# A change to a kernel

A Trainium2 kernel in Tile for eight cores. Each change is traced through the code before it is run; then its result is given, and at the end why.

## The inputs

From the reference program:

~~~python
D_MODEL = 1024
BATCH = 1
SEQ = 128
DEPTH = 2
DEC_BATCH = 1
DEC_SEQ = 1024
PAST_LEN = 256
GRID_W = 64
N_MIXERS = 2
N_HYENA = (DEPTH + 1) // 2
N_MLA = DEPTH // 2
EPS = 1e-6
HY_WIDTH = D_MODEL
SHORT_CONV = 3
FILTER_BANDS = 16
FILTER_EMB = 1 + 2 * FILTER_BANDS
FILTER_HIDDEN = 64
FAST_DECAY_PCT = 0.3
SLOW_DECAY_PCT = 1.5
DECAY_TARGET = 1e-2
N_HEADS = 16
Q_LORA = 384
KV_LORA = 256
QK_NOPE = 64
QK_ROPE = 32
V_HEAD = 64
ROPE_THETA = 10000.0
Q_BLOCK = 128
MLA_IN = Q_LORA + KV_LORA + QK_ROPE + N_HEADS * V_HEAD
kernel_name = 'hybrid_hyena_mla_diffusion_step'
_drawn_inputs = setup_float32
def setup_float32(seed: int = 0) -> dict:
    key = jax.random.key(0)
    ks = iter(jax.random.split(key, 40))
    f32 = jnp.float32
    def nrm(shape, s=1.0):
        return jax.random.normal(next(ks), shape, f32) * s
    D = D_MODEL
    return {
        'x_prompt': nrm((BATCH, SEQ, D)),
        'x_sample': nrm((DEC_BATCH, DEC_SEQ, D)),
        'cache_ckv': nrm((DEC_BATCH, N_MLA, PAST_LEN, KV_LORA)),
        'cache_kpe': nrm((DEC_BATCH, N_MLA, PAST_LEN, QK_ROPE)),
        'c': nrm((DEC_BATCH, D)),
        'c_ctx': nrm((D,)),
        'norm_w': 1.0 + nrm((DEPTH, D), 0.02),
        'ada_w': nrm((DEPTH, D, 3 * D), 0.5 * D ** -0.5),
        'ada_b': nrm((DEPTH, 3 * D), 0.02),
        'hy_w_in': nrm((N_HYENA, D, 4 * HY_WIDTH), D ** -0.5),
        'hy_conv_w': nrm((N_HYENA, SHORT_CONV, 3 * HY_WIDTH), 0.5),
        'hy_conv_b': nrm((N_HYENA, 3 * HY_WIDTH), 0.02),
        'hy_f_w1': nrm((N_HYENA, FILTER_EMB, FILTER_HIDDEN), FILTER_EMB ** -0.5),
        'hy_f_b1': nrm((N_HYENA, FILTER_HIDDEN), 0.02),
        'hy_f_freq': 1.0 + nrm((N_HYENA, FILTER_HIDDEN), 0.1),
        'hy_f_w2': nrm((N_HYENA, FILTER_HIDDEN, FILTER_HIDDEN), FILTER_HIDDEN ** -0.5),
        'hy_f_b2': nrm((N_HYENA, FILTER_HIDDEN), 0.02),
        'hy_f_w3': nrm((N_HYENA, FILTER_HIDDEN, 2 * HY_WIDTH), FILTER_HIDDEN ** -0.5),
        'hy_f_bias': nrm((N_HYENA, HY_WIDTH), 0.1),
        'hy_w_out': nrm((N_HYENA, HY_WIDTH, D), HY_WIDTH ** -0.5),
        'mla_w_in': nrm((N_MLA, D, MLA_IN), D ** -0.5),
        'mla_q_norm': 1.0 + nrm((N_MLA, Q_LORA), 0.02),
        'mla_w_qb': nrm((N_MLA, Q_LORA, N_HEADS * (QK_NOPE + QK_ROPE)), Q_LORA ** -0.5),
        'mla_kv_norm': 1.0 + nrm((N_MLA, KV_LORA), 0.02),
        'mla_w_kvb': nrm((N_MLA, KV_LORA, N_HEADS * (QK_NOPE + V_HEAD)), KV_LORA ** -0.5),
        'mla_w_o': nrm((N_MLA, N_HEADS * V_HEAD, D), (N_HEADS * V_HEAD) ** -0.5),
        'final_norm': 1.0 + nrm((D,), 0.02),
    }
def setup_float32(seed=0):
    import zlib
    import numpy as np
    out = dict(_drawn_inputs(seed))
    spreads = {}
    factors = {'cache_ckv': 8.0,
     'cache_kpe': 8.0,
     'norm_w': 2.977,
     'hy_conv_b': 8.0,
     'hy_f_b1': 8.0,
     'hy_f_freq': 8.0,
     'hy_f_b2': 8.0,
     'hy_f_bias': 3.347,
     'mla_q_norm': 8.0,
     'mla_kv_norm': 7.321,
     'final_norm': 7.588}
    for name, (base, spread) in spreads.items():
        noise = np.random.default_rng([zlib.crc32(name.encode()), seed]).standard_normal(out[name].shape)
        drawn = base * np.exp(spread * noise) if base else spread * noise
        out[name] = __import__('jax').numpy.asarray(drawn.astype(out[name].dtype))
    for name, factor in factors.items():
        out[name] = (out[name] * factor).astype(out[name].dtype)
    return out
def setup_inputs():
    return {k: jnp.asarray(v).astype(jnp.bfloat16) for k, v in setup_float32(0).items()}
~~~

## The kernel

This version passes the check below. Parts that the changes do not touch are left out, as marked.

~~~python
import math
import ml_dtypes
import numpy as np
import concourse.bass as bass
from concourse import mybir
from concourse.kernels.custom_comms.operand import get_peer_info
from concourse.libnrt import PhysicalAddress, logical_to_physical_core_id
from concourse.kernels.custom_comms.mesh import tile_mesh_allgather_device, tile_mesh_alltoall_device
AF = mybir.ActivationFunctionType
ALU = mybir.AluOpType
AX = mybir.AxisListType
BF = mybir.dt.bfloat16
H = mybir.dt.float16
F32 = mybir.dt.float32
G8 = [list(range(8))]
# ... lines 16 to 27 left out
def _consts():
# ... lines 29 to 47 left out
    P = np.stack(
        [
            np.cos(angp(k)) / 16.0,
            np.sin(angp(ks)) / 16.0,
            (np.cos(angp(k)) * wp).T,
            (np.sin(angp(ks)) * wp).T,
# ... lines 54 to 60 left out
    ex = np.zeros((128, 128))
    ex[:, 0] = (-1.0) ** t
    ex[0, :] = (-1.0) ** k
    P = np.concatenate([P, ex[None]])
# ... lines 65 to 67 left out
    def feats(L):
        f32 = np.float32
        tt = np.linspace(0.0, 1.0, L, dtype=f32)[:, None]
        w = (f32(2.0 * math.pi / L) * np.arange(L, dtype=f32))[:, None]
        bands = np.linspace(1e-4, 15, 16, dtype=f32)[None, :]
        z = np.concatenate([tt, np.cos(bands * w), -np.sin(bands * w)], axis=-1).astype(np.float32)
        return z.T
    z = np.concatenate([feats(1024), feats(128)], axis=1)
    z0 = z.astype(bf16)
    z1 = (z - z0.astype(np.float32)).astype(bf16)
    z2 = (z - z0.astype(np.float32) - z1.astype(np.float32)).astype(bf16)
    c["ZF"] = np.concatenate([z0, z1, z2], axis=0)
    mx = math.log(1e-2) / 0.3
    mn = math.log(1e-2) / 1.5
    d = np.abs(np.linspace(mn, mx, 1024, dtype=np.float32)).reshape(8, 128)
    tt = np.concatenate([np.linspace(0.0, 1.0, 1024, dtype=np.float32), np.linspace(0.0, 1.0, 128, dtype=np.float32)])
    c["DC"] = np.exp(-tt[None, None, :] * d[:, :, None]).astype(np.float16)
    inv = (10000.0 ** (-np.arange(0, 16, 2, dtype=np.float32) / 16.0)).astype(np.float32)
    tok = np.arange(1024)
    ar = (tok // 64)[:, None] * inv
# ... lines 88 to 96 stand in the diff
        own[r, :, :, 16:80] = cs[:, :, r * 64 : r * 64 + 64].transpose(1, 0, 2)
        own[r, :, :, 80:144] = cs[:, :, 512 + r * 64 : 576 + r * 64].transpose(1, 0, 2)
    c["CO"] = own
    return c
def kernel(tc, ins, outs):
    nc = tc.nc
    V, S, T, P = nc.vector, nc.scalar, nc.tensor, nc.gpsimd
    C = {k: nc.inline_tensor(v, name="cst" + k) for k, v in _consts().items()}
    pid = nc.partition_id()
# ... lines 106 to 109 left out
    with tc.sbuf_pool(name="main", bufs=1) as sb:
        def tl(shape, dt, name):
            return sb.tile(shape, dt, name=name)
        s1cm = tc.sbuf_pool(name="ph1", bufs=1)
# ... lines 114 to 119 left out
        IH = tl([128, 128], H, "IH")
# ... lines 121 to 132 left out
        wkv = tl([128, 2, 256], BF, "wkv")
# ... lines 134 to 138 left out
        def late_loads():
            for t_ in range(2):
                nc.sync.dma_start(
                    out=coT[64 + 32 * t_ : 96 + 32 * t_], in_=C["CO"][bass.ds(pid, 1), :, t_, :].rearrange("a p t -> (a p) t")
                )
            nc.sync.dma_start(out=wqb[:], in_=ins["mla_w_qb"][0].rearrange("(k p) n -> p k n", p=128))
            nc.sync.dma_start(out=wkv[:], in_=ins["mla_w_kvb"][0].rearrange("(k p) n -> p k n", p=128))
            nc.sync.dma_start(out=cck[:], in_=ins["cache_ckv"][0, 0].rearrange("(a p) d -> p a d", p=128))
            nc.sync.dma_start(out=ckp[:], in_=ins["cache_kpe"][0, 0].rearrange("(a p) d -> p a d", p=128))
        def tab(nm):
            t_ = s1.tile([128, 4, 4, 512], H, name=nm, tag="tab", bufs=2)
            nc.sync.dma_start(out=t_[:], in_=C[nm][:])
            return t_
# ... lines 152 to 174 left out
        ident = IH[:]
# ... lines 176 to 194 left out
        with tc.psum_pool(name="ps1", bufs=8) as ps:
            def pb(shape, dt, name):
                return ps.tile(shape, dt, name=name, tag="b")
            pv = pb([128, 38], BF, "pv")
            T.transpose(pv[:], small[:], identb[0:38, 0:38])
            V.tensor_copy(out=IH[:], in_=identb)
            V.tensor_copy(out=vecs[:, 0:38], in_=pv[:])
            sc = tl([128, 8, 2], H, "sc")
            S.activation(
                sc[:].rearrange("p k c -> p c k"), vecs[:, 0:16].rearrange("p (c k) -> p c k", c=2), AF.Silu
            )
            def ada_mine(l):
                pa = pb([128, 3, 2], F32, "pa")
                for b in range(3):
                    for k in range(8):
                        T.matmul(
                            pa[:, b, :], lhsT=adaw[l][:, k, b * 128 : (b + 1) * 128], rhs=sc[:, k, :],
# ... lines 212 to 215 left out
                V.tensor_tensor(out=am[:], in0=pa[:], in1=ab.unsqueeze(2).to_broadcast([128, 3, 2]), op=ALU.add)
# ... lines 217 to 222 left out
            def ada_mods(l):
                agv = ag[l][:].rearrange("p r (b c) -> p r b c", b=3)
                for cnd in range(2):
# ... lines 226 to 228 left out
                    V.scalar_tensor_tensor(
                        out=A[:, l, cnd, :], in0=mods[:, l, cnd, 8:16], scalar=1.0,
                        in1=vecs[:, rows["nw"] + 8 * l : rows["nw"] + 8 * l + 8], op0=ALU.add, op1=ALU.mult,
# ... lines 232 to 247 left out
            def sq(i):
                src, n_ = own[i]
                jk = s1.tile([128, 1024], BF, name="jk", bufs=1)
                S.activation(
                    jk[0:n_, 0:512], src[:, 0:512], AF.Square, scale=1.0 / 32, accum_out=ss[0:n_, 2 * i : 2 * i + 1]
# ... lines 253 to 257 left out
                P.tensor_scalar(
                    rr[0:n_, i : i + 1], ss[0:n_, 2 * i : 2 * i + 1], ss[0:n_, 2 * i + 1 : 2 * i + 2], EPS,
                    op0=ALU.add, op1=ALU.add,
                )
                P.tensor_tensor(out=rr[0:n_, i : i + 1], in0=rr[0:n_, i : i + 1], in1=mhalf[0:n_], op=ALU.pow)
            def nt(i):
                src, n_ = own[i]
                xh = s1.tile([80, 1024], H, name="xh", tag="xh", bufs=2)
                V.tensor_scalar(xh[0:n_], src[:], rr[0:n_, i : i + 1], None, op0=ALU.mult)
                px = pb([128, 8, 80], H, "px")
                for k in range(8):
                    T.transpose(px[:, k, 0:n_], xh[0:n_, k * 128 : (k + 1) * 128], ident[0:n_, 0:n_])
# ... lines 270 to 276 left out
            def warm(n_):
                p = pb([128, 512], F32, "pf")
                for _ in range(n_):
                    T.matmul(p[:], lhsT=win[:, 0, 2, :], rhs=win[:, 0:4, 2, :], start=True, stop=True)
# ... lines 281 to 335 left out
            n0 = cc.remote_dma_broadcast_einops(f3(hg[0]), f2(hm[0]), remote_sem=cc.sems[1], repeat=pat)
# ... lines 337 to 414 left out
            cc.wait_inc(cc.sems[1], n0, acquire=[f3(hg[0])])
# ... lines 416 to 451 left out
            for i in range(6):
                V.tensor_scalar(dg[:, i, :], ident, nrm[:, i : i + 1], None, op0=ALU.mult)
# ... lines 454 to 457 left out
            for a in range(2):
                V.tensor_tensor(
                    out=uv[:, a, :], in0=z[:, 0:512], in1=z[:, 1023:511:-1], op=(ALU.add, ALU.subtract)[a]
# ... lines 461 to 463 left out
            TI = [s1.tile([128, 2, 4, 512], H, name="TI%d" % i, tag="hg%d" % w) for i, w in enumerate((80, 64))]
# ... lines 465 to 469 left out
            for i in range(4):
                p = pb([128, 4, 128], F32, "pf")
                for j in range(4):
                    cs_ = slice(j * 128, (j + 1) * 128)
# ... lines 474 to 479 left out
                S.copy(out=ffT[:, i], in_=p[:])
# ... lines 481 to 491 left out
            S.copy(out=e512[0:1], in_=pe[:])
# ... lines 493 to 495 left out
            def spectrum(gs):
                for g, src, par, ri, edge in gs:
                    p = pb([128, 4, 128], F32, "pf")
                    for i in range(4):
                        for kt in range(4):
                            T.matmul(
                                p[:, i, :], lhsT=TH[:, g, kt, i * 128 : (i + 1) * 128], rhs=ffT[:, src, kt, :],
                                start=(kt == 0), stop=(kt == 3 and edge is None),
                            )
                        if edge is not None:
                            T.matmul(p[:, i, :], lhsT=PT[:, 8, :], rhs=e512[:, edge, :], start=False, stop=True)
                    S.copy(out=HH[:, par, ri], in_=p[:])
# ... lines 508 to 510 left out
            for kt in range(4):
                T.matmul(p[:], lhsT=altc, rhs=ffT[:, 0, kt, :], start=(kt == 0), stop=False)
# ... lines 513 to 516 left out
            for i in range(2):
                p = pb([128, 4, 128], H, "pf")
                for j in range(4):
                    T.transpose(p[:, j, :], uv[:, i, j * 128 : (j + 1) * 128], ident)
# ... lines 521 to 523 left out
            T.transpose(p[:], z[:, 1026:1154], ident)
# ... lines 525 to 529 left out
            S.copy(out=Hp[:, 0:2, :], in_=p[:])
# ... lines 531 to 536 left out
            m1 = s1.tile([128, 2, 512], H, name="m1", tag="xh", bufs=2)
            m2 = s1.tile([128, 2, 512], H, name="m2", tag="xh", bufs=2)
            def forward(g, src, par, ri):
                p = pb([128, 4, 128], F32, "pf")
                for i in range(4):
                    for kt in range(4):
                        T.matmul(
                            p[:, i, :], lhsT=TF[:, g, kt, i * 128 : (i + 1) * 128], rhs=uvT[:, src, kt, :],
                            start=(kt == 0), stop=(kt == 3),
                        )
                S.copy(out=ZZ[:, par, ri, :], in_=p[:].rearrange("p i c -> p (i c)"))
            def product(par):
# ... lines 549 to 555 left out
                V.tensor_tensor(out=yv[:, 1, :], in0=m1[:, 1, :], in1=m2[:, 0, :], op=ALU.add)
# ... lines 557 to 562 left out
            S.copy(out=Zp[:], in_=pz[:])
# ... lines 564 to 569 left out
            P.tensor_tensor(out=Yp[:, 1, :], in0=Yp[:, 2, :], in1=Yp[:, 3, :], op=ALU.add)
# ... lines 571 to 580 left out
            pP = [pb([128, 256], F32, "pf") for _ in range(2)]
# ... lines 582 to 591 left out
            hv = [slice(256 * a, 256 * a + 256) for a in range(2)]
            for j in range(2):
                inv(pQ, slice(0, 512), ((1, 1), (0, 2)), j)
                if j:
                    S.copy(out=Qs[:], in_=pQ[:])
                for a in range(2):
                    inv(pP[a], hv[a], ((0, 0), (1, 3)), j)
            for a in range(2):
                cs_ = hv[a]
                for h in range(2):
                    t0 = 256 * a if h == 0 else 256 - 256 * a
                    r0 = t0 // 64
                    yo = yy[:, 0, cs_] if h == 0 else yy[:, 1, ::-1][:, cs_]
                    V.tensor_tensor(out=yo, in0=pP[a][:], in1=Qs[:, cs_], op=(ALU.add, ALU.subtract)[h])
                    V.tensor_tensor(
                        out=snd[:, r0 : r0 + 4, 16 + 64 * h : 80 + 64 * h],
# ... lines 608 to 610 left out
            warm(7)
# ... lines 612 to 619 left out
            def mkbig(i, l, c0, cp):
                for cnd, o, w in ((1, 0, 16), (0, 16, 128)):
                    src = A[:, 1, cnd, :] if c0 is None else mods[:, l, cnd, c0 : c0 + 8]
                    cp(
                        out=big[:, i, :, o : o + w], in_=src.unsqueeze(2).to_broadcast([128, 8, w])
                    )
            shq = tl([128, 8, 2], H, "shq")
            V.tensor_copy(out=shq[:].rearrange("p k c -> p c k"), in_=mods[:, 1, :, 0:8])
            mkbig(0, 0, 16, V.tensor_copy), mkbig(1, 1, None, V.tensor_copy), mkbig(3, 1, 16, S.copy)
        s1cm.__exit__(None, None, None)
        latecm = tc.sbuf_pool(name="late", bufs=1)
        late = latecm.__enter__()
# ... lines 632 to 641 stand in the diff
        kvg = tl2([128, 8, 3, 144], H, "kvg")
        qg = tl2([128, 8, 3, 144], H, "qg")
        sg2 = tl2([128, 8, 144], H, "sg2")
        groups = ((0, 80), (80, 64))
        gb = tl2([80, 1024], H, "gb")
        gall = tl2([128, 1024], H, "gall")
        x1t = tl2([80, 1024], H, "x1t")
        K = tl2([128, 2, 1408], H, "K")
        Q = tl2([128, 2, 1152], H, "Q")
# ... lines 651 to 658 stand in the diff
        cc = cccm.__enter__()
        minek = tl2([128, 3, 144], H, "minek")
        P.memset(minek[:, 2, :], 0.0)
# ... lines 662 to 668 stand in the diff
        )
        wqs = tl2([128, 3, 192], H, "wqs")
# ... lines 671 to 687 stand in the diff
        s2 = s2cm.__enter__()
        pvcm = tc.psum_pool(name="psv", bufs=1)
        psv = pvcm.__enter__()
        pscm = tc.psum_pool(name="ps2", bufs=1)
        ps = pscm.__enter__()
        nv = [0]
        def pb(shape, dt, name, tag="s"):
            if tag[0] == "v":
                if tag == "v":
                    nv[0] += 1
                    tag = "va" if nv[0] % 2 else "vb"
                return psv.tile(shape, dt, name=name, tag=tag, bufs=1)
            tag = tag if tag in ("lo", "hi") else "s"
            return ps.tile(shape, dt, name=name, tag=tag, bufs=6 if tag == "s" else 3)
        def relayout(name):
            nonlocal pscm, ps
            pscm.__exit__(None, None, None)
# ... lines 705 to 713 stand in the diff
                T.transpose(p[:, d, a * 128 : (a + 1) * 128], cck[:, a, d * 128 : (d + 1) * 128], identb)
        V.tensor_copy(out=cT[:], in_=p[:])
        p = pb([128, 256], BF, "pt")
        for a in range(2):
# ... lines 718 to 723 stand in the diff
            for k in range(8):
                T.matmul(
                    pbq[:, i, :] if i < 5 else pbq[64:128, i, :], lhsT=lw[i](k) if i < 5 else wrk[:, k, :],
                    rhs=shq[:, k, :], start=(k == 0), stop=(k == 7),
                )
        bq = s2.tile([128, 6, 144], F32, name="bq", tag="tg")
        for r_, sl in ((slice(0, 128), slice(0, 5)), (slice(64, 128), slice(5, 6))):
            for cnd, o, w in ((1, 0, 16), (0, 16, 128)):
                S.copy(
# ... lines 733 to 735 left out
        warm(1)
        xa = s2.tile([128, 8, 144], H, name="xa")
        sq = s2.tile([128, 8, 144], BF, name="sq")
# ... lines 739 to 742 left out
        def grow(dst, o, w, h):
            p = pb([128, 4, 128], F32, "po", "s")
            for j in range(4):
                T.matmul(p[0:w, j, :], lhsT=big[:, 3, 4 * h + j, o : o + w], rhs=ident, start=True, stop=True)
            return lambda: S.copy(out=dst[:, h * 512 : (h + 1) * 512], in_=p[0:w].rearrange("p j c -> p (j c)"))
        def xrow():
            p = pb([128, 8, 128], H, "po", "s")
            for k in range(8):
                T.transpose(p[0:80, k, :], x1T[:, k, 0:80], ident)
            return lambda: S.copy(out=x1t[:], in_=p[0:80].rearrange("p k c -> p (k c)"))
        for mp in range(4):
            p = pb([128, 2, 144], F32, "po", "x")
            ms = slice(2 * mp, 2 * mp + 2)
# ... lines 756 to 763 left out
            xg = s2.tile([128, 2, 144], H, name="xg", bufs=2)
            V.tensor_tensor(out=xg[:], in0=p[:], in1=big[:, 0, ms, :], op=ALU.mult)
            V.tensor_tensor(out=x1T[:, ms, :], in0=xg[:], in1=xoT[:, ms, :], op=ALU.add)
# ... lines 767 to 769 left out
            if mp == 1:
                mkbig(2, 1, 0, S.copy)
# ... lines 772 to 785 left out
        def rstd(out, p, n):
            S.activation(out, p, AF.Ln, scale=1.0 / n, bias=epsc[:])
            S.activation(out, out, AF.Exp, scale=-0.5)
        r1 = s2.tile([128, 144], F32, name="r1")
        r1b = s2.tile([128, 144], H, name="r1b")
        rstd(r1[:], pss[:], 1024)
        lat = {}
        def lat_fin(key, p, i0, nt):
            t_ = lat[key] = s2.tile([128, nt, 144], F32, name="l" + key, tag="gg" if key == "kn" else "lqn")
            V.tensor_tensor(out=t_[:], in0=p[:], in1=r1[:].unsqueeze(1).to_broadcast([128, nt, 144]), op=ALU.mult)
            V.tensor_tensor(out=t_[:], in0=t_[:], in1=bq[:, i0 : i0 + nt, :], op=ALU.add)
            sq_ = s2.tile([128, nt, 144], BF, name="sq" + key)
            S.activation(sq_[:], t_[:], AF.Square)
            return sq_
        S.copy(out=r1b[:], in_=r1[:])
        sqq = lat_fin("qn", plq, 0, 3)
        sqk = lat_fin("kn", plk, 3, 2)
        h2h = [s2.tile([128, 4, 144], H, name="h2%d" % hf) for hf in range(2)]
        def h2_(hf, E_):
            ms = slice(4 * hf, 4 * hf + 4)
            E_.tensor_tensor(
                out=h2h[hf][:], in0=xa[:, ms, :], in1=r1b[:].unsqueeze(1).to_broadcast([128, 4, 144]), op=ALU.mult
            )
            E_.tensor_tensor(out=h2h[hf][:], in0=h2h[hf][:], in1=big[:, 2, ms, :], op=ALU.add)
        h2_(0, P)
        def gate(mp, tag="x"):
            p = pb([128, 2, 144], F32, "po", tag)
            for i in range(2):
                m = 2 * mp + i
                mm(p[:, i, :], lambda k: wmg[:, k, m * 128 : (m + 1) * 128])
            return lambda: S.copy(out=gg[:, 2 * mp : 2 * mp + 2, :], in_=p[:])
        def gate_max():
            P.tensor_scalar(tg[:], gg[:], -80.0, None, op0=ALU.max)
        def gate_fin(i):
            hv = slice(4 * (i % 2), 4 * (i % 2) + 4)
            if i < 6:
                kw = dict(bias=1.0) if i // 2 == 1 else dict(scale=-1.0)
                S.activation(tg[:, hv], tg[:, hv], AF.Ln if i // 2 == 1 else AF.Exp, **kw)
            else:
                P.tensor_tensor(out=sg2[:], in0=tg[:], in1=gg[:], op=ALU.mult)
        mineq = s2.tile([128, 3, 144], H, name="mineq")
# ... lines 827 to 829 left out
        if True:
            def lat_r(key, sq_, nt):
# ... lines 832 to 834 left out
                r = s2.tile([128, 144], F32, name="r" + key)
# ... lines 836 to 838 left out
            kr = s2.tile([128, 144], F32, name="kr")
            V.tensor_tensor(out=kr[64:128], in0=plr[64:128], in1=r1[64:128], op=ALU.mult)
            V.tensor_tensor(out=kr[64:128], in0=kr[64:128], in1=bq[64:128, 5, :], op=ALU.add)
            k1 = s2.tile([128, 144], F32, name="k1")
# ... lines 843 to 846 left out
            n1 = cc.remote_dma_broadcast_einops(f3(qg), f2(mineq), remote_sem=cc.sems[1], repeat="R p f -> S p R f")
            V.tensor_copy(out=minek[64:96, 2, :], in_=k1[96:128])
            V.tensor_tensor(out=minek[64:96, 2, :], in0=k1[64:96], in1=minek[64:96, 2, :], op=ALU.add)
# ... lines 850 to 854 left out
            n0 = cc.remote_dma_broadcast_einops(f3(kvg), f2(minek), remote_sem=cc.sems[0], repeat="R p f -> S p R f")
            h2_(1, V)
            gg = s2.tile([128, 8, 144], F32, name="gg", tag="gg")
            tg = s2.tile([128, 8, 144], F32, name="tg", tag="tg")
            grow(gb, 0, 80, 1)(), xrow()()
            warm(7)
            gate(0)()
            cc.wait_inc(cc.sems[1], n1, acquire=[f3(qg)])
            cc.wait_inc(cc.sems[0], n0, acquire=[f3(kvg)])
        cccm.__exit__(None, None, None)
        ya1 = tl2([64, 8, 1024], BF, "ya1")
        for t_ in (wo[0:1, 0, 0:1], fnb[0:1, 0:1]):
            V.tensor_copy(out=t_, in_=minek[0:1, 1, 0:1])
        nc.sync.dma_start(out=wo[:], in_=ins["mla_w_o"][0].rearrange("(k p) n -> p k n", p=128))
        nc.sync.dma_start(out=fnb[:], in_=ins["final_norm"][:].partition_broadcast(128))
        wog = late.tile([128, 8, 1024], H, name="wog", tag="wmg")
        def fold(*ks):
            for k in ks:
                P.tensor_tensor(out=wog[:, k, :], in0=wo[:, k, :], in1=gall[:], op=ALU.mult)
# ... lines 874 to 902 stand in the diff
            E_.tensor_copy(
                out=K[p0 : p0 + 32, h, 0:1024].rearrange("p (r t) -> p r t", r=8), in_=kvg[64:96, :, 2, 16:144]
            )
            if h:
                for g in range(2):
# ... lines 908 to 965 stand in the diff
        def score(i):
            p = sco[i] = ps.tile([128, 1536], F32, name="sc", tag="sc", bufs=2)
            if tiles[i] is None:
                for h in range(2):
                    lo, hi = KQ[h]
                    T.matmul(
                        p[:, 128 * h : 128 * h + 128], lhsT=Q[lo:hi, h, 1024:1152], rhs=K[lo:hi, h, 1280:1408],
                        start=True, stop=True,
                    )
                return
            h, qt = tiles[i]
            lo, hi = KQ[h]
            for k0, kw in KEYS:
                T.matmul(
                    p[:, k0 : k0 + kw], lhsT=Q[lo:hi, h, qt * 128 : (qt + 1) * 128], rhs=K[lo:hi, h, k0 : k0 + kw],
                    start=True, stop=True,
                )
        def soft(i):
            c = col(i)
            e = eS[:, i % 3, :]
            p = sco[i]
            if tiles[i] is None:
                V.tensor_reduce(nm[:, c : c + 2], p[:, 0:256].rearrange("p (n w) -> p n w", n=2), AX.X, ALU.min)
                for j in range(2):
                    cs = slice(128 * j, 128 * j + 128)
                    S.activation(e[:, cs], p[:, cs], AF.Exp, scale=-1.0, bias=nm[:, c + j : c + j + 1])
            else:
                V.tensor_reduce(nm[:, c : c + 1], p[:, 0:1280], AX.X, ALU.min)
                S.activation(e[:], p[:, 0:1280], AF.Exp, scale=-1.0, bias=nm[:, c : c + 1])
            nb = 10 if tiles[i] else 2
            if i < BYDMA:
# ... lines 997 to 1006 stand in the diff
            S.activation(den[n0 : n0 + 64, 0:qw], po[d0 : d0 + 64, c0 : c0 + qw], AF.Ln)
            S.activation(den[n0 : n0 + 64, 0:qw], den[n0 : n0 + 64, 0:qw], AF.Exp, scale=-1.0)
            late_v.append(lambda: norm_v(po, den, c0, h, q0, qw))
        late_v = []
        def norm_v(po, den, c0, h, q0, qw):
            n0 = 0 if h == 0 else 64
            if q0 == 1024:
                dst = o2[0][:, :, 0:16]
# ... lines 1015 to 1019 left out
            V.tensor_tensor(
                out=dst[n0 : n0 + 64], in0=po[n0 : n0 + 64, c0 : c0 + qw].rearrange("p (r t) -> p r t", r=nr),
                in1=den[n0 : n0 + 64, 0:qw].rearrange("p (r t) -> p r t", r=nr), op=ALU.mult,
            )
        def pv(i):
            if tiles[i] is None:
                po = pb([128, 256], F32, "pv", "va")
                for h in range(2):
                    T.matmul(
                        po[:, 128 * h : 128 * h + 128], lhsT=VV[:, 10, 2 * h : 2 * h + 2, :], rhs=eT[:, i % 4, h, :],
                        start=True, stop=True,
                    )
                return lambda: [norm(po, 128 * h, h, 1024, 128) for h in range(2)]
            h, qt = tiles[i]
            j = qt % 4
            if j == 0:
                blkpo[h, qt // 4] = pb([128, 512], F32, "pv", "vb" if h == (qt < 4) else "va")
            po = blkpo[h, qt // 4]
            for kt in range(10):
                T.matmul(
                    po[:, 128 * j : 128 * j + 128], lhsT=VV[:, kt, 2 * h : 2 * h + 2, :], rhs=eT[:, i % 4, kt, :],
                    start=(kt == 0), stop=(kt == 9),
                )
# ... lines 1043 to 1090 stand in the diff
                fin()
                fresh.extend(late_v[n_:])
            return fin
        fresh = []
# ... lines 1095 to 1112 stand in the diff
        r2 = [s3.tile([128, 8, w], H, name="r2%d" % gi) for gi, (o, w) in enumerate(groups)]
        og = [s3.tile([128, 8, w], H, name="og%d" % gi) for gi, (o, w) in enumerate(groups)]
        ya = [wout[0:80], ya1[:]]
        yb = [s3.tile([w, 1024], BF, name="y%d" % gi) for gi, (o, w) in enumerate(groups)]
        jk = s3.tile([80, 1024], BF, name="jk")
        x2 = s3.tile([80, 1024], F32, name="x2")
        sts = [s3.tile([w, 3], F32, name="sts%d" % gi) for gi, (o, w) in enumerate(groups)]
        a2a = "R P S F -> S P R F"
        with tc.collective(
            replica_groups=G8, shared_outs=[r2[0][:], r2[1][:], ya[0], ya[1]], sems=4
        ) as cc:
# ... lines 1124 to 1126 left out
            def to_first(slot, dst, src):
                for arm in tc.SwitchCoreId([E.Pool], n=256):
# ... lines 1129 to 1137 left out
                    if rank == 0:
                        cc.wait_inc(cc.sems[slot], sum(m.bit_count() for m in masks[1:]), acquire=[dst])
                    else:
                        cc.remote_dma(
                            dst[:, rank], src, remote_sem=cc.sems[slot], pid=pas[0].pnc, routing_id=pas[0].rid,
                            dma_engine_mask=masks[rank],
                        )
            def store(*pieces):
                for arm in tc.SwitchCoreId([E.SP], n=256):
                    if arm.logical % 8 == 0:
                        for dst, own, got in pieces:
                            dv = dst.rearrange("(r p) d -> p r d", r=8)
                            nc.sync.dma_start(out=dv[:, 0], in_=own)
                        for dst, own, got in pieces:
                            dv = dst.rearrange("(r p) d -> p r d", r=8)
                            nc.sync.dma_start(out=dv[:, 1:8], in_=got[:, 1:8])
# ... lines 1154 to 1156 left out
            def rms(gi, parts, mid=None):
                w = groups[gi][1]
                t_ = sts[gi]
                for src, c_, a_ in parts:
                    S.activation(jk[0:w, c_], src, AF.Square, scale=1.0 / 32, accum_out=t_[:, a_ : a_ + 1])
                    if mid and a_ < 2:
                        mid(a_)
                V.scalar_tensor_tensor(
                    out=t_[:, 0:1], in0=t_[:, 0:1], scalar=t_[:, 1:2], in1=t_[:, 2:3], op0=ALU.add, op1=ALU.add
# ... lines 1166 to 1168 left out
                S.activation(t_[:, 0:1], t_[:, 0:1], AF.Ln, bias=epsc[0:w])
                S.activation(t_[:, 0:1], t_[:, 0:1], AF.Exp, scale=-0.5)
            w0 = groups[0][1]
            pf0 = s3.tile([80, 1024], H, name="pf0", tag="pf")
            pw = {}
            CH = (slice(0, 512), slice(512, 768), slice(768, 1024))
            def t0_mm(c_):
                p = pb([w0, 512], F32, "pw", "lo")
# ... lines 1177 to 1179 left out
            def t0_res(c_):
                V.tensor_tensor(out=x2[:, c_], in0=pw[c_.start], in1=gb[:, c_], op=ALU.mult)
                V.tensor_tensor(out=x2[:, c_], in0=x2[:, c_], in1=x1t[:, c_], op=ALU.add)
                P.tensor_tensor(out=pf0[:, c_], in0=x2[:, c_], in1=fnb[0:w0, c_], op=ALU.mult)
            def t0_norm():
                rms(0, [(x2[:, c_], c_, n_) for n_, c_ in enumerate(CH)])
                V.tensor_scalar(yb[0][:], pf0[:], sts[0][:, 0:1], None, op0=ALU.mult)
            flush()
# ... lines 1188 to 1198 stand in the diff
            ogate(0)
# ... lines 1200 to 1205 stand in the diff
            p1 = {c_.start: t_[:, 0 : c_.stop - c_.start] for c_, t_ in zip(CH, p1t)}
            for k in range(8):
                c_ = [c_ for c_ in CH if c_.start <= 128 * k < c_.stop][0]
                o = 128 * k - c_.start
                T.matmul(
                    p1[c_.start][:, o : o + 128], lhsT=x1T[:, k, 80:144], rhs=ident, start=(o == 0), stop=False,
                )
            t0_res(CH[0])
# ... lines 1214 to 1221 left out
            store(
                (outs[1][0][0:512, :], yb[0][16:80, :], ya[0][16:80]), (outs[0][0], yb[0][0:16, :], ya[0][0:16])
            )
            pf1 = s3.tile([64, 1024], H, name="pf1", tag="pf")
# ... lines 1226 to 1228 left out
            rms(1, [(p1[c_.start], c_, n_) for n_, c_ in enumerate(CH)], pf1_)
            V.tensor_scalar(yb[1][:], pf1[:], sts[1][:, 0:1], None, op0=ALU.mult)
            to_first(3, ya[1], yb[1][:])
            store((outs[1][0][512:1024, :], yb[1][:], ya[1]))
# ... lines 1233 to 1237 left out
~~~

## The check

Each version is built for the chip and then run in the instruction-level simulator with its race detector on. The run must end, and the outputs must be finite and agree with the reference within bounds. A version can fail by a data race, a semaphore race, a deadlock, NaN or inf, wrong values, a read of memory that it has not written, or a refusal by the build. The simulator fills memory that was never written with NaN and refuses most reads of bytes that still belong to an earlier tile. Tile gives a tile its slot at its first write; tiles of one tag take their slots in the order in which the code first writes them, while other ready work may be reordered; a deadlock over slots is found when the kernel is built.

## Change 1, to the kernel above

~~~diff
--- before.py
+++ after.py
@@ -88,9 +88,7 @@
     ac = (tok % 64)[:, None] * inv
     a32 = np.concatenate([ar, ar, ac, ac], axis=1).T
     cs = np.stack([np.cos(a32), np.sin(a32)]).astype(np.float32)
-    csr = np.zeros((96, 2, 1024), np.float32)
-    csr[0:32] = csr[64:96] = cs.transpose(1, 0, 2) / -math.sqrt(96.0)
-    c["CS"] = csr
+    c["CS"] = np.concatenate([cs[0], cs[1]] * 2) / np.float32(-math.sqrt(96.0))
     own = np.zeros((8, 32, 2, 144), np.float32)
     own[:, :, 0, 0:16] = 1.0
     for r in range(8):
@@ -632,10 +630,10 @@
         def tl2(shape, dt, name):
             return late.tile(shape, dt, name=name)
         wmg = late.tile([128, 8, 1024], BF, name="wmg", tag="wmg")
-        csT = late.tile([96, 2, 1024], F32, name="csT", tag="csT")
+        csT = late.tile([128, 1024], F32, name="csT", tag="csT")
         wo = tl2([128, 8, 1024], BF, "wo")
         fnb = tl2([128, 1024], BF, "fnb")
-        for t_ in (csT[0:1, 0, 0:1], wmg[0:1, 0, 0:1]):
+        for t_ in (csT[0:1, 0:1], wmg[0:1, 0, 0:1]):
             V.tensor_copy(out=t_, in_=rcv[0:1, 0, 0:1])
         nc.sync.dma_start(out=csT[:], in_=C["CS"][:])
         nc.sync.dma_start(out=wmg[:], in_=ins["mla_w_in"][0][:, 672:1696].rearrange("(k p) n -> p k n", p=128))
@@ -651,8 +649,7 @@
         VV = tl2([128, 11, 4, 64], H, "VV")
         cT = tl2([128, 2, 256], H, "cT")
         wkn = tl2([128, 2, 128], BF, "wkn")
-        wqn = tl2([128, 3, 128], H, "wqn")
-        wqr = tl2([128, 2, 3, 96], H, "wqr")
+        wqh = tl2([128, 2, 3, 128], H, "wqh")
         f2 = lambda t_: t_[:].rearrange("p s t -> p (s t)")
         f3 = lambda t_: t_[:].rearrange("p r s t -> p r (s t)")
         cccm = tc.collective(replica_groups=G8, shared_outs=[f3(kvg), f3(qg)], sems=2)
@@ -662,7 +659,6 @@
         P.memset(VV[:, :, 1:3, :], 1.0)
         P.memset(K[32:64, 1, :], 0.0)
         P.memset(Q[32:64, 1, :], 0.0)
-        P.memset(wqr[:, :, :, 32:64], 0.0)
         P.tensor_copy(
             out=wkn[:].rearrange("p k (h c) -> p k h c", h=2),
             in_=wkv[:].rearrange("p k (h c) -> p k h c", h=2)[:, :, :, 0:64],
@@ -671,17 +667,18 @@
         for k in range(3):
             P.tensor_scalar(wqs[:, k, :], wqb[:, k, :], vec("qn", k), None, op0=ALU.mult)
         wq4 = wqs[:].rearrange("p k (h c) -> p k h c", h=2)
-        P.tensor_copy(out=wqn[:].rearrange("p k (h c) -> p k h c", h=2), in_=wq4[:, :, :, 0:64])
         for h in range(2):
-            c0 = 64 - 64 * h
-            P.tensor_copy(out=wqr[:, 0, :, c0 : c0 + 32], in_=wq4[:, :, h, 64:96])
+            n0, c0 = 64 * h, 64 - 64 * h
+            P.tensor_copy(out=wqh[:, h, :, n0 : n0 + 64], in_=wq4[:, :, h, 0:64])
+            P.tensor_copy(out=wqh[:, h, :, c0 : c0 + 32], in_=wq4[:, :, h, 64:96])
+            c0 += 32
             for g in range(2):
                 P.tensor_scalar(
-                    wqr[:, 1, :, c0 + 16 * g : c0 + 16 * g + 8], wq4[:, :, h, 72 + 16 * g : 80 + 16 * g], -1.0, None,
+                    wqh[:, h, :, c0 + 16 * g : c0 + 16 * g + 8], wq4[:, :, h, 72 + 16 * g : 80 + 16 * g], -1.0, None,
                     op0=ALU.mult,
                 )
                 P.tensor_copy(
-                    out=wqr[:, 1, :, c0 + 16 * g + 8 : c0 + 16 * g + 16], in_=wq4[:, :, h, 64 + 16 * g : 72 + 16 * g]
+                    out=wqh[:, h, :, c0 + 16 * g + 8 : c0 + 16 * g + 16], in_=wq4[:, :, h, 64 + 16 * g : 72 + 16 * g]
                 )
         S.preload_act_table_set("natural_log_exp_and_others")
         s2cm = tc.sbuf_pool(name="ph2", bufs=1)
@@ -705,9 +702,32 @@
             pscm = tc.psum_pool(name=name, bufs=1)
             ps = pscm.__enter__()
         def warm(n_, tag="s"):
-            p = pb([128, 512], F32, "pt", tag)
+            p = pb([128, 512], F32, "pt") if tag == "s" else ps.tile([128, 512], F32, name="pt", tag=tag, bufs=2)
             for _ in range(n_):
                 T.matmul(p[:], lhsT=IH[:], rhs=PT[:, 0:4, :], start=True, stop=True)
+        def ksl(slot, o, w):
+            if o < 1024:
+                return kvg[:, o // 128 : (o + w) // 128, slot, 16:144]
+            if o < 1280:
+                return cT[:, slot, o - 1024 : o - 1024 + w]
+            return kvg[:, :, slot, 0:16]
+        def kexp(parts, tag):
+            p = pb([128, 512], F32, "pt", tag)
+            o0 = parts[0][0]
+            w0 = sum(w for _, w in parts)
+            for o, w in parts:
+                for k in range(2):
+                    T.matmul(
+                        p[:, o - o0 : o - o0 + w], lhsT=wkn[:, k, :], rhs=ksl(k, o, w), start=(k == 0), stop=(k == 1)
+                    )
+            return p, o0, w0
+        def kput(pk, h, eng):
+            p, o0, w0 = pk
+            r = slice(64 * h, 64 * h + 64)
+            if eng is S:
+                S.copy(out=K[r, h, o0 : o0 + w0], in_=p[r, 0:w0])
+            else:
+                V.tensor_copy(out=K[r, h, o0 : o0 + w0], in_=p[r, 0:w0])
         p = pb([128, 2, 256], BF, "pt")
         for a in range(2):
             for d in range(2):
@@ -718,6 +738,16 @@
             T.transpose(p[64:96, a * 128 : (a + 1) * 128], ckp[:, a, :], identb)
         V.tensor_copy(out=K[64:96, 0, 1024:1280], in_=p[64:96, :])
         V.tensor_copy(out=K[0:32, 1, 1024:1280], in_=p[64:96, :])
+        pk = kexp(((1024, 256),), "s")
+        kput(pk, 0, S), kput(pk, 1, V)
+        p = pb([128, 2, 2, 64], F32, "pt")
+        for i in range(2):
+            for k in range(2):
+                T.matmul(
+                    p[:, i], lhsT=cT[:, k, 128 * i : 128 * i + 128],
+                    rhs=wkv[:].rearrange("p k (h c) -> p k h c", h=2)[:, k, :, 64:128], start=(k == 0), stop=(k == 1),
+                )
+        V.tensor_copy(out=VV[:, 8:10, 0:4:3, :], in_=p[:])
         lw = [lambda k, i=i: wmi[:, k, i * 128 : (i + 1) * 128] for i in range(5)]
         pbq = pb([128, 6, 2], F32, "pt")
         for i in range(6):
@@ -874,29 +904,6 @@
         o2 = [tl2([128, 8, w], H, "o2%d" % i) for i, (o, w) in enumerate(groups)]
         s3 = late
         stg = s3.tile([128, 3, 128], H, name="stg")
-        def ksl(slot, o, w):
-            if o < 1024:
-                return kvg[:, o // 128 : (o + w) // 128, slot, 16:144]
-            if o < 1280:
-                return cT[:, slot, o - 1024 : o - 1024 + w]
-            return kvg[:, :, slot, 0:16]
-        def kexp(parts, tag):
-            p = pb([128, 512], F32, "pt", tag)
-            o0 = parts[0][0]
-            w0 = sum(w for _, w in parts)
-            for o, w in parts:
-                for k in range(2):
-                    T.matmul(
-                        p[:, o - o0 : o - o0 + w], lhsT=wkn[:, k, :], rhs=ksl(k, o, w), start=(k == 0), stop=(k == 1)
-                    )
-            return p, o0, w0
-        def kput(pk, h, eng):
-            p, o0, w0 = pk
-            r = slice(64 * h, 64 * h + 64)
-            if eng is S:
-                S.copy(out=K[r, h, o0 : o0 + w0], in_=p[r, 0:w0])
-            else:
-                V.tensor_copy(out=K[r, h, o0 : o0 + w0], in_=p[r, 0:w0])
         def krope(h):
             p0 = 64 - 64 * h
             E_ = P if h else V
@@ -908,58 +915,63 @@
                     p0 = 64 - 64 * g
                     P.tensor_copy(out=K[p0 : p0 + 32, g, 1280:1408], in_=stg[64:96, 2, :])
         scale = 1.0 / math.sqrt(96.0)
-        qt1 = s2.tile([96, 2, 512], H, name="qt1")
+        qt1 = s2.tile([128, 512], H, name="qt1")
+        qt2 = s2.tile([128, 512], H, name="qt2")
         qsl = {0: (16, 64), 512: (80, 64), 1024: (0, 16)}
-        def qexp(o, w, tag):
+        def qmm(out, h, o):
             c0, cw = qsl[o]
+            for k in range(3):
+                T.matmul(out, lhsT=wqh[:, h, k, :], rhs=qg[:, :, k, c0 : c0 + cw], start=(k == 0), stop=(k == 2))
+        def qset(h, o, tag):
             p = pb([128, 512], F32, "pt", tag)
-            for k in range(3):
-                T.matmul(p[:, 0:w], lhsT=wqn[:, k, :], rhs=qg[:, :, k, c0 : c0 + cw], start=(k == 0), stop=(k == 2))
-            S.activation(Q[0:64, 0, o : o + w], p[0:64, 0:w], AF.Copy, scale=-scale)
-            S.activation(Q[64:128, 1, o : o + w], p[64:128, 0:w], AF.Copy, scale=-scale)
-        def qrope(o, w, tag, js=(0, 1)):
-            c0, cw = qsl[o]
-            got = {}
-            for j in js:
-                p = pb([96, 512], F32, "pt", tag)
-                for k in range(3):
-                    T.matmul(
-                        p[:, 0:w], lhsT=wqr[:, j, k, :], rhs=qg[:, :, k, c0 : c0 + cw], start=(k == 0), stop=(k == 2)
-                    )
-                got[j] = p
+            qmm(p[:], h, o)
             def fin():
-                if o == 1024:
-                    for h in range(2):
-                        p0 = 64 - 64 * h
-                        V.tensor_scalar(
-                            Q[p0 : p0 + 32, h, o : o + w], got[0][p0 : p0 + 32, 0:w], -scale, None, op0=ALU.mult
-                        )
-                    return
-                for j, p in got.items():
-                    V.tensor_tensor(out=qt1[:, j, :], in0=p[:], in1=csT[:, j, o : o + w], op=ALU.mult)
-                if js[-1] == 1:
-                    for h in range(2):
-                        p0 = 64 - 64 * h
-                        (P if o or h else V).tensor_tensor(
-                            out=Q[p0 : p0 + 32, h, o : o + w], in0=qt1[p0 : p0 + 32, 0, :],
-                            in1=qt1[p0 : p0 + 32, 1, :], op=ALU.add,
-                        )
+                n0, r0 = 64 * h, 64 - 64 * h
+                t_ = slice(o, o + 512)
+                V.tensor_tensor(out=qt1[r0 : r0 + 64, :], in0=p[r0 : r0 + 64, :], in1=csT[r0 : r0 + 64, t_], op=ALU.mult)
+                S.activation(Q[n0 : n0 + 64, h, t_], p[n0 : n0 + 64, :], AF.Copy, scale=-scale)
+                E_ = P if o or h else V
+                E_.tensor_copy(out=qt2[r0 : r0 + 32, :], in_=qt1[r0 + 32 : r0 + 64, :])
+                E_.tensor_tensor(
+                    out=Q[r0 : r0 + 32, h, t_], in0=qt1[r0 : r0 + 32, :], in1=qt2[r0 : r0 + 32, :], op=ALU.add
+                )
             return fin
         wvv = wkv[:].rearrange("p k (h c) -> p k h c", h=2)
-        def vexp(k0):
-            kts = list(range(k0, min(k0 + 4, 11)))
-            p = pb([128, 4, 2, 64], F32, "pt", "va")
-            for i, kt in enumerate(kts):
-                for k in range(2):
-                    T.matmul(
-                        p[:, i], lhsT=ksl(k, kt * 128, 128) if kt < 10 else stg[:, k, :], rhs=wvv[:, k, :, 64:128], start=(k == 0), stop=(k == 1)
-                    )
-            S.copy(out=VV[:, k0 : k0 + len(kts), 0:4:3, :], in_=p[:, 0 : len(kts)])
+        def vmm(out, kt):
+            for k in range(2):
+                T.matmul(
+                    out, lhsT=ksl(k, kt * 128, 128) if kt < 10 else stg[:, k, :], rhs=wvv[:, k, :, 64:128],
+                    start=(k == 0), stop=(k == 1),
+                )
+        def vexp(k0, tag):
+            p = pb([128, 4, 2, 64], F32, "pt", tag)
+            for i in range(4):
+                vmm(p[:, i], k0 + i)
+            return lambda: S.copy(out=VV[:, k0 : k0 + 4, 0:4:3, :], in_=p[:])
+        def prompt_ops(tag):
+            p = pb([128, 4, 128], F32, "pt", tag)
+            for k in range(2):
+                T.matmul(p[:, 0, :], lhsT=wkn[:, k, :], rhs=stg[:, k, :], start=(k == 0), stop=(k == 1))
+            for h in range(2):
+                qmm(p[:, 1 + h, :], h, 1024)
+            vmm(p[:, 3, :], 10)
+            def fin():
+                for h in range(2):
+                    n0, r0 = 64 * h, 64 - 64 * h
+                    V.tensor_scalar(
+                        Q[r0 : r0 + 32, h, 1024:1152], p[r0 : r0 + 32, 1 + h, :], -scale, None, op0=ALU.mult
+                    )
+                for h in range(2):
+                    n0 = 64 * h
+                    S.copy(out=K[n0 : n0 + 64, h, 1280:1408], in_=p[n0 : n0 + 64, 0, :])
+                    S.activation(Q[n0 : n0 + 64, h, 1024:1152], p[n0 : n0 + 64, 1 + h, :], AF.Copy, scale=-scale)
+                S.copy(out=VV[:, 10, 0:4:3, :], in_=p[:, 3, :].rearrange("p (h c) -> p h c", h=2))
+            return fin
         nm = s3.tile([128, 18], F32, name="nm")
         KQ = [(0, 96), (0, 128)]
         tiles = [(h, 4 * g + j) for g in range(2) for h in range(2) for j in range(4)]
-        tiles.insert(8, None)
-        col = lambda i: i if i < 9 else i + 1
+        tiles.insert(6, None)
+        col = lambda i: i if i < 7 else i + 1
         blkpo = {}
         sco = {}
         KEYS = ((0, 512), (512, 512), (1024, 256))
@@ -997,10 +1009,15 @@
                 nc.sync.dma_start_transpose(out=eT[:, i % 4, 0:nb, :], in_=e[:, 0 : 128 * nb])
         def turn(i):
             for g in range(2):
-                p = tp[i][g]
-                for k in range(5):
-                    T.transpose(p[:, k, :], eS[:, i % 3, (5 * g + k) * 128 : (5 * g + k + 1) * 128], ident)
-                (V.tensor_copy if g else S.copy)(out=eT[:, i % 4, 5 * g : 5 * g + 5, :], in_=p[:])
+                if i == 16 or g == 0:
+                    p = ps.tile([128, 10, 128], H, name="pt", tag="sc", bufs=2)
+                for k in range(5 * g, 5 * g + 5):
+                    T.transpose(p[:, k, :], eS[:, i % 3, k * 128 : k * 128 + 128], ident)
+                gs = slice(5 * g, 5 * g + 5)
+                if i == 16:
+                    (V.tensor_copy if g else S.copy)(out=eT[:, i % 4, gs, :], in_=p[:, gs, :])
+            if i < 16:
+                V.tensor_copy(out=eT[:, i % 4], in_=p[:])
         def norm(po, c0, h, q0, qw):
             n0, d0 = (0, 64) if h == 0 else (64, 0)
             den = s3.tile([128, 512], F32, name="den", tag="den", bufs=2)
@@ -1043,48 +1060,44 @@
             if i >= 13:
                 return (lambda: norm(po, 128 * (j - 1), h, 128 * (qt - 1), 256)) if j % 2 else None
             return (lambda: norm(po, 0, h, 512 * (qt // 4), 512)) if j == 3 else None
-        relayout("ps3")
-        qexp(0, 512, "lo")
-        fin_q = qrope(0, 512, "lo")
+        fin_q = qset(0, 0, "s")
         fin_q(), krope(0)
-        pk = [kexp(((0, 512),), "hi"), kexp(((512, 512),), "hi"), kexp(((1024, 256), (1280, 128)), "hi")]
-        kput(pk[0], 0, S), kput(pk[1], 0, S), kput(pk[2], 0, V)
+        warm(2)
+        pk = [kexp(((0, 512),), "va"), kexp(((512, 512),), "vb")]
+        kput(pk[0], 0, S), kput(pk[1], 0, S)
         P.tensor_copy(
             out=stg[:].rearrange("p j (r t) -> p j r t", r=8), in_=kvg[:, :, :, 0:16].rearrange("p r j t -> p j r t")
         )
         krope(1)
-        kput(pk[2], 1, S), kput(pk[0], 1, S), kput(pk[1], 1, S)
+        kput(pk[0], 1, S), kput(pk[1], 1, S)
         relayout("ps4")
         eS = sb.tile([128, 3, 1280], H, name="eS", tag="big")
         eT = sb.tile([128, 4, 10, 128], H, name="eT", tag="wmi")
         LAG, BYDMA = 4, 15
         sides = {
-            0: [lambda: vexp(0)],
-            1: [lambda: vexp(4)],
-            2: [lambda: vexp(8)],
-            3: [lambda: qexp(512, 512, "vb"), lambda: gate_max()],
-            4: [lambda: qrope(512, 512, "vb", (0,))],
-            5: [lambda: qrope(512, 512, "vb", (1,)), lambda: gate_fin(0)],
-            6: [lambda: qexp(1024, 128, "vb"), lambda: gate_fin(1)],
-            7: [lambda: qrope(1024, 128, "vb", (0,)), lambda: gate_fin(2)],
+            0: [lambda: qset(1, 0, "va"), lambda: vexp(0, "vb")],
+            1: [lambda: vexp(4, "va"), lambda: gate(1, "vb")],
+            2: [lambda: prompt_ops("va"), lambda: gate(2, "vb")],
+            3: [lambda: gate(3, "vb"), lambda: gate_max()],
+            4: [lambda: qset(0, 512, "vb")],
+            5: [lambda: qset(1, 512, "vb"), lambda: gate_fin(0)],
+            6: [lambda: gate_fin(1)],
+            7: [lambda: states("vb"), lambda: gate_fin(2)],
             8: [lambda: fold(0, 1, 2, 3)],
             9: [lambda: gate_fin(3)],
-            10: [lambda: gate_fin(4), lambda: states(0), lambda: fold(4, 5, 6, 7)],
-            11: [lambda: gate_fin(5), lambda: states(1)],
+            10: [lambda: gate_fin(4), lambda: fold(4, 5, 6, 7)],
+            11: [lambda: gate_fin(5)],
             12: [lambda: gate_fin(6)],
-            14: [lambda: states(2)],
         }
-        after = {i: [lambda i=i: gate(i + 1, "vb")] for i in range(3)}
         def step(i, norm_now=True):
             score(i)
             fin = pv(i - LAG) if i >= LAG else None
             post = [f() for f in sides.get(i, ())]
-            post += [f() for f in after.get(i, ())]
             soft(i)
             for f in post:
                 if f:
                     f()
-            flush(len(fresh) if i not in (12, 13) else 0)
+            flush(len(fresh) if i != 11 else 0)
             fresh[:] = []
             if fin and norm_now:
                 n_ = len(late_v)
@@ -1095,18 +1108,17 @@
         def flush(keep=0):
             while len(late_v) > keep:
                 late_v.pop(0)()
-        def states(d):
-            slot, cw = ((0, 128), (1, 128), (2, 32))[d]
-            p0 = 64 if slot == 2 else 0
-            p = pb([128, 128], H, "pt", "va")
-            T.transpose(p[:, 0:cw], stg[p0 : p0 + cw, slot, :], ident[p0 : p0 + cw, p0 : p0 + cw])
+        def states(tag):
+            p = pb([128, 288], H, "pt", tag)
+            for slot, p0, cw in ((0, 0, 128), (1, 0, 128), (2, 64, 32)):
+                T.transpose(
+                    p[:, 128 * slot : 128 * slot + cw], stg[p0 : p0 + cw, slot, :], ident[p0 : p0 + cw, p0 : p0 + cw]
+                )
             def fin():
-                sto = s3.tile([128, 128], BF, name="sto%d" % d)
-                V.tensor_copy(out=sto[:, 0:cw], in_=p[:, 0:cw])
-                if slot < 2:
-                    nc.sync.dma_start(out=outs[2][0, 0][:, slot * 128 : (slot + 1) * 128], in_=sto[:])
-                else:
-                    nc.sync.dma_start(out=outs[3][0, 0], in_=sto[:, 0:32])
+                sto = s3.tile([128, 288], BF, name="sto")
+                V.tensor_copy(out=sto[:], in_=p[:])
+                nc.sync.dma_start(out=outs[2][0, 0], in_=sto[:, 0:256])
+                nc.sync.dma_start(out=outs[3][0, 0], in_=sto[:, 256:288])
             return fin
         for i in range(15):
             step(i)
@@ -1188,11 +1200,9 @@
             send(0)
             step(15)
             fin3 = step(16, False)
-            relayout("ps5")
-            tp = {i: [pb([128, 5, 128], H, "pt", t_) for _ in range(2)] for i, t_ in ((16, "lo"), (15, "hi"))}
             pv(13), turn(15)
             fin4 = pv(14)
-            turn(16), warm(1, "lo"), pv(15), warm(4, "hi")
+            turn(16), warm(1, "sc"), pv(15), warm(4, "sc")
             fin3(), fin4()
             fin5 = pv(16)
             flush(len(late_v) - 1)
@@ -1200,6 +1210,7 @@
             flush()
             fin5(), flush()
             send(1)
+            relayout("ps5")
             for c_ in CH:
                 t0_mm(c_)
             p1t = [pb([64, 512], F32, "p1", "hi") for n_ in range(3)]
~~~

### Trace

1. Diff, hunk by hunk.
 - `c["CS"]` becomes [128,1024]; `csT` follows, with tag "csT" kept.
 - `wqn`/`wqr` merge into `wqh` [128,2,3,128]; one memset goes and the copies are re-indexed.
 - `warm` takes tag "sc"; `ksl`, `kexp`, `kput` move earlier.
 - Cache K columns 1024:1280 and `VV[:, 8:10]` are produced early.
 - `qexp`/`qrope` become `qmm`/`qset` with `qt1`, `qt2`; `vexp` returns a closure; `prompt_ops` is new.
 - The prompt tile moves from index 8 to 6 and `col` changes.
 - `turn` uses "sc" tiles.
 - `relayout("ps3")` goes and `relayout("ps5")` moves later.
 - `sides` is rewritten and `after` goes; the flush exception becomes step 11.
 - `states` packs three transposes into one tile.

2. Tables. `cs[0]` is [32,1024], so rows 0:32 and 64:96 hold cos, and 32:64 and 96:128 hold sin, each over -sqrt(96). For h=0, `wqh` columns 0:64 are nope, 64:96 rope, 96:128 rotated (c0=96; g=0 fills 96:112, g=1 fills 112:128). For h=1: 64:128 nope, 0:32 rope, 32:64 rotated. All 128 columns are written, so the removed memset leaves no gap.

3. `qset`. Does the partition shift work? For h=0, r0=64: `qt1[64:128]` is product with cos and sin, `qt2[64:96]` takes `qt1[96:128]`, and Q[64:96] is the sum. The add's inputs both start in quadrant 2. PSUM is read by VectorE and ScalarE only; the GpSimd variants touch SBUF only. For h=1 rows 0:64 behave alike, and Q[32:64,1] stays at its memset zero. The values match the intended rotation.

4. Early cache work. `cT` is copied out of its PSUM tile before `kexp(((1024, 256),), "s")`, and `wkn` is filled before. K rows 0:64 of head 0 and 64:128 of head 1 receive 1024:1280. The new V tile is 2×128 fp32 in one bank, its groups run one after another, and `VV[:, 8:10, 0:4:3, :]` is disjoint from the ones at 1:3. Nothing is missing there.

5. Prompt index. The list is now 0-3 (h0, qt0-3), 4-5 (h1, qt0-1), 6 None, 7-8 (h1, qt2-3), 9-12 (h0, qt4-7), 13-16 (h1, qt4-7). `col` gives 0..6, then 8 for tile 7 and 17 for tile 16; None takes 6 and 7. score(4) needs Q of head 1, whose `fin` runs in step 0; score(6) needs `prompt_ops`, step 2; score(9) and score(13) need steps 4 and 5; pv(0) at step 4 needs VV 0:10, written by step 1. Producers precede consumers.

6. Tags "va" and "vb". pv(0..3) use "va" from step 4, after `prompt_ops` ended there. pv(4) takes "vb" at step 8, after `states` in step 7. pv(6) takes "va" at step 10; the `norm_v` of block (0,0) is queued at step 7, kept in step 8 as fresh, and emitted in step 9. At step 12 pv(8) ends block (1,0) in "vb" and queues `norm_v`. At step 13 pv(9) first-writes a new "vb" tile, while that `norm_v` is issued only at step 14. Is this a slot deadlock? `norm_v` reads `po` and `den` and needs nothing from pv(9), so as ready work it may be scheduled while pv(9) waits for the slot. There is no cycle in the printed dependencies, though the ordering is tight.

7. `turn`. A [128,10,128] fp16 tile is 2560 bytes; each 256-byte transpose stays inside a bank (k=0..7 in the first, 8 and 9 in the second). For i=16 two tiles are used and only the written halves are copied. eT slot 3 for i=15 was last read by pv(11) at step 15, and slot 0 for i=16 by pv(12) at step 16. The copies hit free slots.

8. `sides[3]` against the removed `after`. Old: `after = {i: [lambda i=i: gate(i + 1, "vb")] for i in range(3)}` ran gate(1), gate(2), gate(3) in steps 0, 1, 2, with their copies emitted in those steps, and `gate_max()` came in step 3. New: steps 1 and 2 hold gate(1) and gate(2), and step 3 is `[lambda: gate(3, "vb"), lambda: gate_max()]`. Does gate(3)'s write precede the read by `gate_max`?
 `step` runs `post = [f() for f in sides.get(i, ())]`. The first call traces gate(3)'s matmuls and returns `lambda: S.copy(out=gg[:, 2 * mp : 2 * mp + 2, :], in_=p[:])`, unexecuted. The second call executes at once `P.tensor_scalar(tg[:], gg[:], -80.0, None, op0=ALU.max)`, reading all of `gg[:, 0:8]`. Then `soft(3)` is traced, and only `for f in post: if f: f()` emits the copy into `gg[:, 6:8]`.

9. Who wrote `gg[:, 6:8]` earlier? gate(0) wrote 0:2 before the attention loop, gate(1) 2:4 in step 1, gate(2) 4:6 in step 2. No printed line writes 6:8 before step 3. `gg` is fp32 [128,8,144], so 6:8 is bytes 3456..4607 of its slot. The tag-mate `lkn`, [128,2,144] fp32, covers only bytes 0..1151. So those bytes hold either the simulator's NaN fill or the remains of an earlier tile from another pool. Tile follows program order: the later S.copy becomes a write after the read, so the scheduler will hold it behind the read and cannot reverse the two. The fault stands on every schedule.

10. `states`. One tile of 288 fp16 is 576 bytes, slot 2 fills 256:288, and `sto` goes to two stores. `stg` is filled before. In order.

11. Weighing. The slot wait of step 6 resolves by reordering and is the lesser risk. The read of `gg[:, 6:8]` before its only write is certain, and it precedes any output comparison. If a NaN survived the max it would spread to the gate, but the read itself of unwritten bytes comes first. The forecast is a failed read of memory not yet written.

Verdict before the run: it reads memory that it has not written, or goes out of bounds (chance of passing: 4 in 100).

### Result

The version deadlocked.

~~~text
concourse.bass_interp.DeadlockException: Deadlock detected!
Tile pv_1802 (needed by I-1803, InstMatmult from kernel.py::1056) is waiting for a slot of tag 'vb' of pool 'psv' (bufs=1); all of that tag's slots are held by pv_1699.
If the tiles on a line above must be live at the same time, raise bufs= for their tag or give some of them another tag.
Core 0, ins I-1804, InstMatmult from kernel.py::1056 deadlocked waiting for instruction I-1803, InstMatmult from kernel.py::1056 to start in instruction I-1804
Core 0, ins I-1805, InstMatmult from kernel.py::1056 deadlocked waiting for instruction I-1804, InstMatmult from kernel.py::1056 to start in instruction I-1805
Core 0, ins I-1815, InstDmaTransposeAnt from kernel.py::1009 deadlocked waiting for instruction I-1810, InstMa
~~~

## Trying a fix

Tag 'vb' has one slot. pv_1699 is block (1, 0), whose last matmuls are pv(8) in step 12; pv_1802 is block (0, 1), first written by pv(9) in step 13 as I-1803. Step 6 of the trace names this wait. After pv(8), `fin()` queues `norm_v`, the last reader of the old block, behind step 12's flush; step 13 keeps it as fresh, so it is issued in step 14, after pv(9). Moving the prompt tile from index 8 to 6, together with the flush exception, now `i != 11`, set this off: before, block (1, 0) ended in step 11. I-1815 is likely soft(13)'s transpose, waiting for pv(9) to read `eT` slot 1; the message is cut there. Issuing the old block's last read before pv(9) would free the slot, so the end of step 12 fits. Steps 8 and 9 find a separate slip: `gate_max()` runs before gate(3)'s copy. It is mended too.

~~~diff
--- before.py
+++ after.py
@@ -1079,5 +1079,5 @@
             1: [lambda: vexp(4, "va"), lambda: gate(1, "vb")],
             2: [lambda: prompt_ops("va"), lambda: gate(2, "vb")],
-            3: [lambda: gate(3, "vb"), lambda: gate_max()],
+            3: [lambda: gate(3, "vb"), lambda: gate_max],
             4: [lambda: qset(0, 512, "vb")],
             5: [lambda: qset(1, 512, "vb"), lambda: gate_fin(0)],
@@ -1104,4 +1104,6 @@
                 fin()
                 fresh.extend(late_v[n_:])
+                if i == 12:
+                    flush()
             return fin
         fresh = []
~~~

The last read of block (1, 0) now precedes the first write of block (0, 1), so tag 'vb' frees its slot in program order. Returning `gate_max` uncalled puts it in `post`, behind gate(3)'s copy, so all of `gg` is written. Step 13 then finds `late_v` empty and its flush does nothing. Tag 'va' and the two `den` slots recount cleanly. No buffer grows. A later fault in `turn` or the left-out lines remains possible. Chance of passing: 80 in 100.

The patched version passed the check.

The run confirms that issuing `norm_v` before pv(9) frees the slot; the patched version was not run on a chip. It cures the fault for the check and gives up the deferral of block (1, 0)'s `norm_v`, which was traced behind soft(14)'s reduce and now stands ahead of soft(13)'s. A flush just before pv(9) in step 13 would be another place. The two hunks ran together, so neither the flush nor the `gate_max` mend was tested alone.

## Why change 1 failed

The deciding rule, from the message: the new tile waits until the old holder leaves the slot. The ring is likely closed by the engine queues: `norm_v` stands on VectorE behind soft(14)'s reduce, which needs score(14), behind pv(9) on TensorE. Before the change, `i not in (12, 13)` emptied the queue in step 12, one step ahead of pv(9).

For `gg[:, 6:8]` the rule is that a read traced before the write is kept before it.

On a chip. The build stops while the instructions are being ordered, so no program exists and nothing reaches a chip.

The trace in hindsight. Step 6 went wrong. It reached the pair and the one-step gap, then closed it: "it may be scheduled while pv(9) waits for the slot". That assumed `norm_v` would get past the work traced between it and pv(9); the engine queues were not followed.

Two protections went with the change: the prompt's place, moved by `tiles.insert(6, None)`, and the flush exception, now `i != 11`. The diff prints both.

Step 11 repeated the error with "resolves by reordering", which the result refutes, and ranked this below a fault met only at run time, although a slot deadlock stops the build.

Steps 8 and 9 stand by the code, but the deadlock came first and no run showed that read. In the patched version `gate_max` is called in `post`, after gate(3)'s copy into `gg[:, 6:8]`.

To carry over. When a change shifts a tile order or a deferred flush, find for each reuse of a tag's slot, most of all where `bufs=1`, where the old tile's last reader is traced. If that is after the new tile's first write, follow both engines' queues before trusting reordering to free the slot.
